# A change to a kernel

A Trainium2 kernel in raw Bass. Each change is traced through the code before it is run; then its result is given, and at the end why.

## The inputs

From the reference program:

~~~python
D_MODEL = 1024
BATCH = 1
SEQ = 512
DEPTH = 2
A_HEADS = 8
A_HEAD_DIM = 64
A_V_DIM = 2 * A_HEAD_DIM
A_WIDTH = A_HEADS * A_V_DIM
B_HEADS = 8
B_QK_DIM = 64
B_V_DIM = 128
B_WIDTH = B_HEADS * B_V_DIM
CONV_WIDTH = 4
CHUNK = 64
Q_BLOCK = 128
ROPE_THETA = 10000.0
EPS = 1e-6
NEG_INIT = -1e30
SPLITS = (
    A_HEADS * 2 * A_HEAD_DIM,
    A_HEADS * 2 * A_HEAD_DIM,
    A_WIDTH,
    A_WIDTH,
    2 * B_HEADS * B_QK_DIM,
    B_WIDTH,
    B_HEADS,
    B_HEADS,
    B_WIDTH,
    B_WIDTH,
    D_MODEL,
    D_MODEL,
)
D_IN = sum(SPLITS)
RET_HEADS = 4
RET_QK_DIM = 128
RET_V_DIM = 256
RET_CHUNK = 128
SB_HEADS = 8
SB_HEAD_DIM = 128
SB_BLOCK = 128
D_FF = 4 * D_MODEL
ROPE_BASE = 10000.0
NORM_EPS = 1e-6
GN_EPS = 1e-5
RET_QK = RET_HEADS * RET_QK_DIM
RET_V = RET_HEADS * RET_V_DIM
SB_W = SB_HEADS * SB_HEAD_DIM
IN_SIZES = (RET_QK, RET_QK, RET_V, RET_V, SB_W, SB_W, SB_W, D_MODEL, D_MODEL)
D_IN_2 = RET_QK * 2 + RET_V * 2 + SB_W * 3 + D_MODEL * 2
def setup_inputs(seed=0):
    out = dict(first_inputs(seed))
    for name, value in second_inputs(seed + 1).items():
        if name != "x":
            out[name + "_2"] = value
    return out
def setup_inputs(seed=0):
    import zlib
    import numpy as np
    out = dict(_drawn_inputs(seed))
    spreads = {}
    factors = {'q_norm_g': 6.205,
     'k_norm_g': 5.398,
     'attn_norm_g': 3.233,
     'conv_b': 5.672,
     'igate_b': 64.0,
     'mlstm_norm_g': 7.953,
     'g_mix_2': 2.984,
     'g_final_2': 7.397,
     'g_mlp_2': 3.921}
    for name, (base, spread) in spreads.items():
        noise = np.random.default_rng([zlib.crc32(name.encode()), seed]).standard_normal(out[name].shape)
        drawn = base * np.exp(spread * noise) if base else spread * noise
        out[name] = __import__('jax').numpy.asarray(drawn.astype(out[name].dtype))
    for name, factor in factors.items():
        out[name] = (out[name] * factor).astype(out[name].dtype)
    return out
~~~

## The kernel

This version passes the check below. Parts that the changes do not touch are left out, as marked.

~~~python
import math
from contextlib import ExitStack, contextmanager
import numpy as np
import concourse.bass as bass
from concourse import mybir
F32 = mybir.dt.float32
F32R = mybir.dt.float32r
BF16 = mybir.dt.bfloat16
I32 = mybir.dt.int32
ACT = mybir.ActivationFunctionType
ALU = mybir.AluOpType
AX_X = mybir.AxisListType.X
P = 128
D = 1024
S = 512
DEPTH = 2
KT = D // P
TB = S // P
# ... lines 19 to 22 left out
B_HEADS, B_DK, B_DV = 8, 64, 128
AQ, AK, AV, AZ, BQK, BV, BO, BZ, GA1, GB1 = (KT * i for i in range(10))
GATES = 6 * D
R_HEADS, R_DK, R_DV = 4, 128, 256
# ... lines 27 to 29 left out
SOFF = [0, 512, 1024, 896]
# ... lines 31 to 34 left out
RING = 4
# ... lines 36 to 101 left out
    def at(self, name, more=0, div=1, times=1):
        v = (self.n.get(name, 0) + more) // div * times
        for reg, per in self.terms:
            k = per.get(name, 0)
            assert k % div == 0, (name, k, div)
            if k:
                v = reg * (k // div * times) + v
        return v
# ... lines 110 to 142 left out
class Memory:
    def __init__(self, nc, ctx):
# ... lines 145 to 257 left out
        self.va0 = place.put("va0", [P, TB, B_DV + 4])
        self.va1 = place.put("va1", [P, TB, B_DV + 4])
        self.e0 = place.put("e0", [P, TRI])
        self.hs = place.put("hs", [P, TB, B_DV])
        self.h_sq = place.put("h_sq", [P, TB, B_DV])
# ... lines 263 to 266 left out
        self.row = place.put("row", [P, 2, S])
# ... lines 268 to 278 left out
        self.rvT0 = place.put("rvT0", [P, S])
        self.rvT1 = place.put("rvT1", [P, S])
        self.rv_hi = place.put("rv_hi", [P, TB, R_DV], F32R)
        self.dec = place.put("dec", [P, S])
        self.rg0 = place.put("rg0", [P, S])
        self.rg1 = place.put("rg1", [P, S])
        self.stq_lo = place.put("stq_lo", [P, S], F32R)
        self.sv_lo = place.put("sv_lo", [P, TB, S_DH], F32R)
        self.rv_lo = place.put("rv_lo", [P, TB, R_DV], F32R)
        self.sw_hi = place.put("sw_hi", [P, TRI], F32R)
        low = place.cursor
        self.sw_lo = place.put("sw_lo", [P, TRI], F32R)
        place = Region(nc, low, o_rest)
        self.rq_cos = place.put("rq_cos", [P, S])
        self.rk_cos = place.put("rk_cos", [P, S])
        place = Region(nc, o_u + 4 * S * 4, o_rest)
        self.ro = place.put("ro", [P, TB, R_DV])
        place = Region(nc, o_u + 8 * S * 4, o_rest)
        self.left = place.put("left", [P, TRI])
        place = Region(nc, o_a, o_w)
        self.up_hi = place.put("up_hi", [P, 16, S], F32R)
        self.up_lo = place.put("up_lo", [P, 16, S], F32R)
        place = Region(nc, o_u, o_rest)
        self.m0 = place.put("m0", [P, S])
        self.m1 = place.put("m1", [P, S])
        self.mm0 = place.put("mm0", [P, S])
        self.mm1 = place.put("mm1", [P, S])
        place = Region(nc, o_u, o_rest)
        self.yq_lo = place.put("yq_lo", [P, S], F32R)
        self.yk_lo = place.put("yk_lo", [P, S], F32R)
        self.yq_hi = place.put("yq_hi", [P, S], F32R)
        self.yk_hi = place.put("yk_hi", [P, S], F32R)
        place = Region(nc, o_u + 4 * S * 4, o_rest)
        self.rq_lo = place.put("rq_lo", [P, S], F32R)
        self.rk_lo = place.put("rk_lo", [P, S], F32R)
        self.rq_hi = place.put("rq_hi", [P, S], F32R)
        self.rk_hi = place.put("rk_hi", [P, S], F32R)
        self.va, self.e = [self.va0, self.va1], [self.e0, self.e1]
        self.rvT, self.rg = [self.rvT0, self.rvT1], [self.rg0, self.rg1]
        self.m, self.mm = [self.m0, self.m1], [self.mm0, self.mm1]
        self.bank = [ctx.enter_context(nc.psum_tensor(f"bank{i}", [P, 512], F32)) for i in range(8)]
SEMAPHORES = """
raw_in0 raw_in1 raw_in2 raw_in3 acc_free0 acc_free1 split out_ready out_done used w_step pv_done h_ready
misc_free xn_ready xT_done sq_ready ss_done vT_ready vT_done qk_ready scores_done rows_begun score1_done a_ready p_ready turned
v_ready aT_ready on_ready oT_done wif_ready gates_done rows_ready erow_ready pe_step rowsT_done row_in
hs_ready row_out bqk_ready bs_done bvT_ready bvT_done bw_ready bv_ready bpv_done bon_ready boT_done sk_ready
z_done svT_ready svT_done om_ready w_ready wT_done sw_hi_ready sw_ready sv_ready so_free so_done rvT_ready rvT_done rqk_ready
rs_done rw_ready rv_ready rpv_done ro_ready roT_done branch_a branch_b u_ready col_in ident_in masks_ready up_ready
act_step x_done gain_in rms_ready h_hi_ready prm_in rstd_ready max_ready o_rstd_ready f_in row_ln_ready
rows_m_ready bsig_ready pcol_ready e_ready b_rstd_ready gate_ready og_ready sA_ready sB_ready mask_in
pos_in angles_ready sin_ready lam_sum lam_exp rot_q_in rot_k_in sig_ready yq_ready yk_ready zg_ready table_in
# ... lines 330 to 336 stand in the diff
    with ctx:
        m = Memory(nc, ctx)
        rows = nc.dram_tensor("rows", (B_HEADS // 2, 2 * S), F32, kind="Internal").ap()
        s = {name: ctx.enter_context(nc.semaphore(name)) for name in SEMAPHORES}
        x_in = [s[f"x_in{b}"] for b in range(TB)]
        raw_in = [s[f"raw_in{i}"] for i in range(RING)]
        acc_free = [s["acc_free0"], s["acc_free1"]]
        acc = [m.bank[0], m.bank[1]]
# ... lines 345 to 351 stand in the diff
        order = (3, 2, 1, 0)
        halves = ((3, 2), (1, 0))
        turn = [m.bank[2][:, 0:512], m.bank[4][:, 0:384], m.bank[6][:, 0:384]]
        pairs = ((1, 3), (3, 2), (2, 1), (0, 0))
        pv = m.bank[3]
        xb = [m.bank[2 + i] for i in range(TB)]
        turned = [[m.bank[6], m.bank[2]], [misc, m.bank[3]], [m.bank[6], m.bank[4]], [m.bank[3], m.bank[2]]]
        angles_turned, rows_turned = m.bank[5], m.bank[2]
        x_rows = t["x"].rearrange("b (t p) d -> p (b t) d", p=P)
        block = ctx.enter_context(nc.Block())
        @block.sync
        def _(sp):
            at = Place(sp)
            def panel(w, l, n):
                slot = at.slot(RING)
                sp.wait_ge(s["used"], at.at("panel", 1))
                sp.dma_start(m.raw[:, slot], t[w][bass.ds(l, 1), bass.ds(n, 1)].squeeze(0).squeeze(0)
                             ).then_inc(raw_in[slot], 16)
                at.add("panel")
            def merge(l, gates, ga, gb, wa, wb):
                with at.loop(KT, panel=4) as n:
                    panel(gates, l, n + ga)
                    panel(gates, l, n + gb)
                    panel(wa, l, n)
                    panel(wb, l, n)
            def project(l, w):
                with at.loop(2, panel=4) as c:
                    for q in range(KT // 2):
                        panel(w, l, c * (KT // 2) + q)
            for b in range(2):
                sp.dma_start(m.x[:, b], x_rows[:, b]).then_inc(x_in[b], 16)
            with at.loop(DEPTH, panel=PANELS_L1) as l:
                panel("w_in", l, AQ)
                panel("w_in", l, AK)
                panel("w_in", l, AV)
                with at.loop(A_HEADS - 1, panel=4) as i:
                    panel("w_in", l, i + (AQ + 1))
                    panel("w_in", l, i + (AK + 1))
                    panel("w_in", l, i + (AV + 1))
                    panel("w_in", l, i + AZ)
                panel("w_in", l, AZ + A_HEADS - 1)
                with at.loop(B_HEADS // 2, panel=8) as j:
                    panel("w_in", l, j + BQK)
                    panel("w_in", l, j + (BQK + B_HEADS // 2))
                    panel("w_in", l, j * 2 + BV)
                    panel("w_in", l, j * 2 + (BV + 1))
                    for a in range(2):
                        panel("w_in", l, j * 2 + (BO + a))
                        panel("w_in", l, j * 2 + (BZ + a))
                merge(l, "w_in", GA1, GB1, "w_out_a", "w_out_b")
                project(l, "w_o")
# ... lines 403 to 433 left out
        def _(pool):
            at = Place(pool)
            def split_panel():
# ... lines 437 to 439 left out
                for half in range(2):
                    w = slice(half * 512, half * 512 + 512)
# ... lines 442 to 451 left out
        def _(pe):
# ... lines 453 to 455 left out
            def product(dst, hi, lo, rhs_hi, rhs_lo, first, last, **more):
                nc.tensor.matmul(dst, hi, rhs_lo, start=first, stop=False, **more)
                nc.tensor.matmul(dst, lo, rhs_hi, start=False, stop=False, **more)
                return nc.tensor.matmul(dst, hi, rhs_hi, start=False, stop=last, **more)
            def gemm(x_hi, x_lo):
# ... lines 461 to 464 left out
                for k in range(KT):
                    if k == KT // 2:
                        pe.wait_ge(s["split"], at.at("panel", times=2) + 2)
                    w = slice(k * P, k * P + P)
                    mm = product(acc[c][:], m.w_hi[:, slot, w], m.w_lo[:, slot, w], x_hi[:, k], x_lo[:, k],
# ... lines 470 to 473 left out
            def first_panels():
                slots = [(at.n.get("panel", 0) + i) % RING for i in range(2)]
                banks = [acc[(at.n.get("acc", 0) + i) % 2] for i in range(2)]
                def half(i, tok):
                    for k in range(KT):
                        w = slice(k * P, k * P + P)
                        mm = product(banks[i][:, tok], m.w_hi[:, slots[i], w], m.w_lo[:, slots[i], w],
                                     m.h_hi[:, k, tok], m.h_lo[:, k, tok], k == 0, k == KT - 1)
                    return mm
                early, late = slice(0, 2 * P), slice(2 * P, S)
# ... lines 484 to 498 left out
            def project(x_hi, x_lo, tiles, ready, before, last):
                count = tiles // 2
                held = HELD if last else 1
                def part(q, b):
                    slot, tok = (at.n.get("panel", 0) + q) % RING, slice(b * P, b * P + P)
                    for k in range(2):
                        w = slice(k * 512, k * 512 + 512)
                        kt = 2 * q + k
                        mm = product(xb[b][:], x_hi[:, kt, tok], x_lo[:, kt, tok], m.w_hi[:, slot, w],
                                     m.w_lo[:, slot, w], kt == 0, kt == tiles - 1)
                    return mm
                for q in range(count - held):
                    pe.wait_ge(s["split"], at.at("panel", q + 1, times=2))
                    pe.wait_ge(s[ready], before + (2 * q + 2))
                    for b in range(TB):
                        if q == 0:
                            pe.wait_ge(s["x_done"], at.at("xb", times=TB) + (TB + b + 1))
                        mm = part(q, b)
                    mm.then_inc(s["used"], 1)
                for b in range(TB):
                    for q in range(count - held, count):
# ... lines 520 to 522 left out
                        mm = part(q, b)
# ... lines 524 to 534 left out
            def turn_block(b):
# ... lines 536 to 538 left out
                elif b > 1:
# ... lines 540 to 563 left out
            def scores():
                pe.wait_ge(s["qk_ready"], at.at("a", 1, times=2))
                pe.wait_ge(s["on_ready"], at.at("a", 1))
                for both in pairs:
                    if both[1] == 1:
                        pe.wait_ge(s["score1_done"], at.at("a", 1))
                    for part in range(3):
                        for k, qb in enumerate(both):
                            r = slice(64 * k, 64 * k + 64)
                            tok, keys = slice(qb * P, qb * P + P), slice(0, (qb + 1) * P)
                            q = m.q_lo if part == 1 else m.q_hi
                            key = m.k_lo if part == 0 else m.k_hi
                            mm = nc.tensor.matmul(sq[k][qb], q[r, tok], key[r, keys], start=part == 0, stop=part == 2)
                            if part == 2 and both == pairs[0] and k == 0:
                                mm.then_inc(s["score1_done"], 1)
                            elif part == 2 and both in pairs[1:] and (k, qb) in ((0, 3), (1, 1), (1, 0)):
                                mm.then_inc(s["scores_done"], 1)
            def weight_turns(g):
                pe.wait_ge(s["a_ready"], at.at("a", times=TB) + (1, 2, 4)[g])
                start = QOFF[groups[g][0]]
                for qb in groups[g]:
                    for sb in range(qb + 1):
                        o = QOFF[qb] + sb * P
                        mm = nc.tensor.transpose(turn[g][:, o - start:o - start + P], m.p0[:, o:o + P], m.ident[:])
                mm.then_inc(s["turned"], 1)
            def values(g):
                if g == 0:
                    pe.wait_ge(s["v_ready"], at.at("a", 1))
                    pe.wait_ge(s["max_ready"], at.at("a", times=TB) + TB)
                pe.wait_ge(s["aT_ready"], at.at("a", times=len(groups)) + (g + 1))
                for qb in groups[g]:
                    for sb in range(qb + 1):
                        o = QOFF[qb] + sb * P
                        mm = nc.tensor.matmul(pv[:, qb * P:qb * P + P], m.p1[:, o:o + P], m.v[:, sb],
                                              start=sb == 0, stop=sb == qb)
                if g == len(groups) - 1:
                    mm.then_inc(s["pv_done"], 1)
            def output_turns():
                pe.wait_ge(s["on_ready"], at.at("a", 2))
                misc_bank()
                turn4(misc, lambda b: m.o_sb[:, b]).then_inc(s["oT_done"], 1)
            def h_gemm():
                gemm(m.h_hi, m.h_lo)
            def gate_rows():
                pe.wait_ge(s["wif_ready"], at.at("layer", 1))
                misc_bank()
                for k in range(KT):
                    mm = product(misc[0:16, :], m.wif_hi[:, k], m.wif_lo[:, k], m.h_hi[:, k], m.h_lo[:, k],
                                 k == 0, k == KT - 1)
                mm.then_inc(s["gates_done"], 1)
            def row_turns():
                pe.wait_ge(s["rows_ready"], at.at("layer", 1))
                pe.wait_ge(s["erow_ready"], at.at("layer", 1))
                pe.sem_inc(s["pe_step"], 1)
                for i, row in enumerate((m.grow, m.floor)):
                    for b in range(TB):
# ... lines 620 to 647 stand in the diff
                pe.wait_ge(s["bon_ready"], at.at("pair", times=2) + (a + 1))
                misc_bank()
                turn4(misc, lambda b: m.hs[:, b]).then_inc(s["boT_done"], 1)
            def z_scores(a):
                pe.wait_ge(s["sk_lo_ready"], at.at("r", times=2) + (a + 1))
                if a == 0:
                    pe.wait_ge(s["rw_ready"], at.at("r", times=3) + 4)
                for qb in ZORDER:
                    tok, n = slice(qb * P, qb * P + P), (qb + 1) * P
                    more = dict(skip_group_check=True)
                    nc.tensor.matmul(zt[qb], m.stq_hi[:, tok], m.stk_lo[:, 0:n], start=True, stop=False, **more)
                    nc.tensor.matmul(zt[qb][:, qb * P:n], m.ident_b[:], m.mx_b[:], start=False, stop=False, **more)
                    nc.tensor.matmul(zt[qb], m.stq_lo[:, tok], m.stk_hi[:, 0:n], start=False, stop=False, **more)
                    mm = nc.tensor.matmul(zt[qb], m.stq_hi[:, tok], m.stk_hi[:, 0:n], start=False, stop=True, **more)
                    if qb != 2:
                        mm.then_inc(s["z_done"], 1)
            def s_value_turns(a):
                pe.wait_ge(s["svT_ready"], at.at("r", times=2) + (a + 1))
                misc_bank()
                turn4(misc, lambda b: m.svT[:, b * P:b * P + P]).then_inc(s["svT_done"], 1)
            def stick_turns(a):
                pe.wait_ge(s["w_ready"], at.at("r", times=2) + (a + 1))
                for sb in (0, 1, 3, 2):
                    for qb in range(sb, TB):
                        o = ZOFF[qb] + sb * P
                        mm = nc.tensor.transpose(st[sb][:, (qb - sb) * P:(qb - sb) * P + P], m.om[:, o:o + P],
                                                 m.ident[:])
                    if sb != 1:
                        mm.then_inc(s["wT_done"], 1)
            def s_values(a):
                pe.wait_ge(s["sw_ready"], at.at("r", times=2) + (a + 1))
                pe.wait_ge(s["sv_ready"], at.at("r", times=2) + (a + 1))
                pe.wait_ge(s["so_free"], at.at("r", times=2) + (a + 1))
                for sb in range(TB):
                    n = S - sb * P
                    w = slice(SOFF[sb], SOFF[sb] + n)
                    mm = product(m.bank[5][:, sb * P:S], m.sv_hi[:, sb], m.sv_lo[:, sb], m.sw_hi[:, w],
                                 m.sw_lo[:, w], sb == 0, sb == TB - 1)
                mm.then_inc(s["so_done"], 1)
            def r_value_turns(half):
                pe.wait_ge(s["rvT_ready"], at.at("r", times=2) + (half + 1))
                misc_bank()
                turn4(misc, lambda b: m.rvT[half][:, b * P:b * P + P]).then_inc(s["rvT_done"], 1)
            def r_scores():
                pe.wait_ge(s["rqk_ready"], at.at("r", 1, times=2))
                pe.wait_ge(s["bank2_free"], at.at("r", 1))
                for sb in reversed(range(TB)):
                    keys, tok = slice(sb * P, sb * P + P), slice(sb * P, S)
                    mm = product(st[sb], m.rk_hi[:, keys], m.rk_lo[:, keys], m.rq_hi[:, tok], m.rq_lo[:, tok],
                                 True, True)
                mm.then_inc(s["rs_done"], 1)
            def r_values():
                pe.wait_ge(s["rv_ready"], at.at("r", 1, times=2))
                for qb in range(TB):
# ... lines 702 to 704 left out
                    for sb in range(qb + 1):
                        w = SOFF[sb] + (qb - sb) * P
                        mm = product(m.bank[5 + qb // 2][:, o:o + R_DV], m.sw_hi[:, w:w + P], m.sw_lo[:, w:w + P],
                                     m.rv_hi[:, sb], m.rv_lo[:, sb], sb == 0, sb == qb)
                mm.then_inc(s["rpv_done"], 1)
            def r_output_turns(half):
# ... lines 711 to 713 left out
                turn4((misc, m.bank[2])[half], lambda b: m.ro[:, b, half * P:half * P + P]).then_inc(s["roT_done"], 1)
# ... lines 715 to 719 left out
                    gemm(m.a_hi, m.a_lo)
                    pe.wait_ge(s["branch_b"], at.at("merge", 1, times=KT))
                    gemm(m.b_hi, m.b_lo)
                at.add("merge")
            def project_merged():
                for c in range(2):
                    project(m.u_hi, m.u_lo, KT, "u_ready", at.at("merge", -1, times=KT) + 1, c == 1)
            pe.wait_ge(s["ident_in"], 16)
            pe.wait_ge(s["angles_ready"], 1)
            turn4(angles_turned, lambda b: m.angles[:, b].rearrange("p r f -> p (r f)")).then_inc(s["angT_done"], 1)
            turn_block(0)
            turn_block(1)
            pe.sem_inc(s["used"], RING - 2)
            with at.loop(DEPTH, panel=PANELS_L1, acc=PANELS_L1 - PANELS_D, xb=2, norm=1, layer=1, merge=1,
                         a=A_HEADS, pair=B_HEADS // 2, misc=PE_MISC_L1):
                first_panels()
                pe.wait_ge(s["masks_ready"], 5)
                group_sum(0, 0)
                h_gemm()
                group_sum(1, 0)
                value_turns(0)
                gate_rows()
                with at.loop(A_HEADS - 1, panel=4, acc=4, a=1, misc=4):
                    scores()
                    h_gemm()
                    h_gemm()
                    group_sum(0, 1)
                    for g in range(len(groups)):
                        weight_turns(g)
                    h_gemm()
                    group_sum(1, 1)
                    for g in range(len(groups)):
                        values(g)
                    value_turns(1)
                    h_gemm()
                    output_turns()
                    at.add("a")
                scores()
                h_gemm()
                h_gemm()
                h_gemm()
                for g in range(len(groups)):
                    weight_turns(g)
                h_gemm()
                for g in range(len(groups)):
                    values(g)
                h_gemm()
                output_turns()
                row_turns()
                at.add("a")
                at.add("layer")
# ... lines 771 to 781 stand in the diff
                    h_gemm()
                    m_output_turns(1)
                    at.add("pair")
                with at.loop(B_HEADS // 2 - 1, panel=8, acc=8, pair=1, misc=4):
                    pair_of_heads()
                    for _ in range(4):
                        h_gemm()
                pair_of_heads()
                merge()
                project_merged()
            with at.loop(DEPTH, panel=PANELS_L2, acc=PANELS_L2 - PANELS_D - 2 * PANELS_DOWN, xb=6, norm=2,
                         merge=1, r=R_HEADS, half=2, misc=PE_MISC_L2):
                def attention_turn(first):
                    if first:
                        first_panels()
                    else:
                        h_gemm()
                        h_gemm()
                    h_gemm()
                    h_gemm()
                    r_value_turns(0)
                    h_gemm()
                    r_value_turns(1)
                    r_scores()
                    h_gemm()
                    r_values()
                    z_scores(0)
                    h_gemm()
                    h_gemm()
                    s_value_turns(0)
                    stick_turns(0)
                    h_gemm()
                    s_values(0)
                    z_scores(1)
                    h_gemm()
                    h_gemm()
                    s_value_turns(1)
                    stick_turns(1)
                    h_gemm()
                    s_values(1)
                    r_output_turns(0)
                    r_output_turns(1)
                    at.add("r")
                attention_turn(True)
                with at.loop(R_HEADS - 1, panel=12, acc=12, r=1, misc=5):
                    attention_turn(False)
                merge()
                project_merged()
                for f in range(2):
                    if f == 0:
                        first_panels()
# ... lines 833 to 843 left out
        def _(act):
            at = Place(act)
            activation = nc.scalar.activation
            def own(ins):
                ins.then_inc(s["act_step"], at.add("own"))
# ... lines 849 to 940 left out
            def qk_out(which, dst, sq_buf):
# ... lines 942 to 944 left out
                act.sem_inc(s["qk_copied"], 1)
# ... lines 946 to 962 left out
            def exponentials():
                for j, qb in enumerate(order):
                    act.wait_ge(s["max_ready"], at.at("a", times=TB) + (j + 1))
                    w = slice(QOFF[qb], QOFF[qb] + (qb + 1) * P)
                    for k, p in enumerate((m.p0, m.p1)):
                        i = 2 * qb + k
                        ins = activation(p[:, w], p[:, w], ACT.Exp, bias=m.sm[:, 20 + i:21 + i], scale=-1.0,
                                         accum_out=m.sm[:, 28 + i:29 + i])
                    ins.then_inc(s["p_ready"], 1)
# ... lines 972 to 975 left out
            def head_rstd():
                act.wait_ge(s["pv_done"], at.at("a", 2))
                for b in range(TB):
                    ins = activation(m.o_sq[:, b], pv[:, b * P:b * P + P], ACT.Square,
                                     scale=m.sm[:, 36 + 2 * b:37 + 2 * b], accum_out=m.sm[:, 48 + b:49 + b])
                own(ins)
                inv_sqrt(m.sm[:, 52:56], m.sm[:, 48:52], 1.0 / A_DV, m.col[:, 2:3], s["o_rstd_ready"])
            def sigmoid_out(dst, ready, free):
                c = panel_done()
                ins = activation(dst[:], acc[c][:], ACT.Sigmoid)
                if free:
                    own(ins)
                    act.sem_inc(acc_free[c], 1)
                    act.sem_inc(ready, 1)
                else:
                    ins.then_inc(ready, 1)
# ... lines 992 to 1006 left out
            def m_sigmoid(src, dst, ready_src):
                act.wait_ge(ready_src, at.at("pair", 1))
                activation(dst[:], src[:], ACT.Sigmoid).then_inc(s["bsig_ready"], 1)
            def m_decays(a):
                act.wait_ge(s["diag_ready"], at.at("pair", times=2) + (a + 1))
                act.wait_ge(s["pcol_ready"], at.at("pair", 1))
                for sb in range(TB):
                    bias, o = m.pcol[:, a, sb:sb + 1], SOFF[sb]
                    ins = activation(m.e[a][:, o:o + P], m.row_diag[:, a, sb * P:sb * P + P], ACT.Exp, bias=bias)
                    if sb < TB - 1:
                        ins = activation(m.e[a][:, o + P:o + S - sb * P], m.row[:, a, (sb + 1) * P:S], ACT.Exp,
                                         bias=bias)
                ins.then_inc(s["e_ready"], 1)
            def m_values_out(a):
                act.wait_ge(s["bvT_done"], at.at("pair", times=2) + (a + 1))
                own(activation(m.va[a][:, :, 0:B_DV], misc[:].rearrange("p (b e) -> p b e", e=P), ACT.Copy))
                act.sem_inc(s["misc_free"], 1)
                act.sem_inc(s["bv_ready"], 1)
            def m_rstd(a):
                act.wait_ge(s["hs_ready"], at.at("pair", times=2) + (a + 2))
                for b in range(TB):
                    ins = activation(m.h_sq[:, b], m.hs[:, b], ACT.Square, accum_out=m.sm[:, 68 + b:69 + b])
                own(ins)
                inv_sqrt(m.sm[:, 72:76], m.sm[:, 68:72], 1.0 / B_DV, m.col[:, 2:3], s["b_rstd_ready"])
            def m_o_gate(a):
                act.wait_ge(s["gate_ready"], at.at("pair", times=2) + (a + 1))
                sigmoid_out(m.og, s["og_ready"], free=True)
            def stick_kept(a):
                for i, (o, n) in enumerate(ST_BANKS):
                    act.wait_ge(s["z_done"], at.at("r", times=6) + (3 * a + i + 1))
                    activation(m.om[:, o:o + n], m.bank[2 + i][:, 0:n], ACT.Sigmoid,
                               scale=-1.0).then_inc(s["om_ready"], 1)
            def stick_weights_high(a):
                for i, (o, n) in enumerate(ST_BANKS):
                    act.wait_ge(s["wT_done"], at.at("r", times=6) + (3 * a + i + 1))
                    activation(m.sw_hi[:, o:o + n], m.bank[2 + i][:, 0:n], ACT.Copy).then_inc(s["sw_hi_ready"], 1)
# ... lines 1043 to 1045 left out
            def r_weights_high():
                for i, (o, n) in enumerate(ST_BANKS):
                    act.wait_ge(s["rom_ready"], at.at("r", times=3) + (i + 1))
                    activation(m.sw_hi[:, o:o + n], m.om[:, o:o + n], ACT.Copy).then_inc(s["rw_hi_ready"], 1)
            def r_qk_out(dst):
                c = panel_done()
                own(activation(dst[:], acc[c][:], ACT.Copy))
                act.sem_inc(s["rqk_copied"], 1)
# ... lines 1054 to 1081 left out
            with at.loop(DEPTH, panel=PANELS_L1, acc=PANELS_L1 - PANELS_D, norm=1, proj=1, layer=1, a=A_HEADS,
                         pair=B_HEADS // 2, u=KT, own=ACT_L1) as l:
# ... lines 1084 to 1130 left out
                def pair_of_heads():
# ... lines 1132 to 1141 left out
                    at.add("pair")
# ... lines 1143 to 1145 left out
                with at.loop(B_HEADS // 2 - 1, panel=8, acc=8, pair=1, own=ACT_B) as j:
# ... lines 1147 to 1220 left out
        def _(dve):
            at = Place(dve)
            tt, ts, stt = nc.vector.tensor_tensor, nc.vector.tensor_scalar, nc.vector.scalar_tensor_tensor
            for name, credit in (("misc_free", 1), ("on_ready", 1), ("hs_ready", 1),
# ... lines 1225 to 1227 left out
            def own(ins):
                ins.then_inc(s["dve_step"], at.add("own"))
# ... lines 1230 to 1247 left out
            def h_low(b):
                for j in range(2):
                    dve.wait_ge(s["h_hi_ready"], at.at("norm", times=KT) + (2 * b + j + 1))
                    tiles, tok = slice(j * TB, j * TB + TB), slice(b * P, b * P + P)
                    ins = tt(m.h_lo[:, tiles, tok], turned[b][j][:].rearrange("p (k t) -> p k t", t=P),
                             m.h_hi[:, tiles, tok].bitcast(F32), ALU.subtract)
                    if turned[b][j] is misc:
                        own(ins)
                        dve.sem_inc(s["misc_free"], 1)
                        dve.sem_inc(s["h_ready"], 1)
                    else:
                        ins.then_inc(s["h_ready"], 1)
# ... lines 1260 to 1311 left out
            def cosines(which, ahead):
                dve.wait_ge(s["qk_copied"], at.at("a", ahead, times=2) + (which + 1))
# ... lines 1314 to 1327 left out
            def maxima(i, ahead):
# ... lines 1329 to 1332 left out
                for k, p in enumerate((m.p0, m.p1)):
                    ins = nc.vector.tensor_tensor_reduce(
                        p[:, QOFF[qb]:QOFF[qb] + (qb + 1) * P], sq[k][qb], m.mq_row[:, (TB - 1 - qb) * P:],
                        op0=ALU.add, op1=ALU.min, scale=m.sm[:, 84 + 2 * qb + k:85 + 2 * qb + k], scalar=-BIG_NEG,
                        accum_out=m.sm[:, 20 + 2 * qb + k:21 + 2 * qb + k])
                ins.then_inc(s["max_ready"], 1)
            def combine(half):
                dve.wait_ge(s["p_ready"], at.at("a", times=TB) + 2 * (half + 1))
                lo = halves[half][1]
                sums, inverse = m.sm[:, 28 + 2 * lo:32 + 2 * lo], m.sm[:, 36 + 2 * lo:40 + 2 * lo]
                own(nc.vector.reciprocal(inverse, sums))
                own(stt(m.sm[:, 44 + lo:46 + lo], sums.rearrange("p (b k) -> p b k", k=2)[:, :, 0],
                        m.prm[:, NEG_LAMBDA:NEG_LAMBDA + 1], inverse.rearrange("p (b k) -> p b k", k=2)[:, :, 1],
                        ALU.mult, ALU.mult))
                for qb in halves[half]:
                    w = slice(QOFF[qb], QOFF[qb] + (qb + 1) * P)
                    stt(m.p0[:, w], m.p1[:, w], m.sm[:, 44 + qb:45 + qb], m.p0[:, w], ALU.mult,
                        ALU.add).then_inc(s["a_ready"], 1)
            def masked(ahead):
                dve.wait_ge(s["pv_done"], at.at("a", ahead + 1))
                dve.wait_ge(s["rstd_ready"], at.at("a", ahead, times=2) + 1)
                for i in range(TB):
                    maxima(i, ahead)
            def weights():
                for half in range(2):
                    combine(half)
            def head_normalised():
                dve.wait_ge(s["o_rstd_ready"], at.at("a", 1))
                own(tt(m.sm[:, 56:60].unsqueeze(2), m.sm[:, 52:56].unsqueeze(2),
                       m.sm[:, 36:44].rearrange("p (b k) -> p b k", k=2)[:, :, 0:1], ALU.mult))
                tt(m.o_sb[:], pv[:].rearrange("p (b e) -> p b e", e=P),
                   m.sm[:, 56:60].unsqueeze(2).to_broadcast([P, TB, P]), ALU.mult).then_inc(s["on_ready"], 1)
            def head_gate():
                dve.wait_ge(s["sig_ready"], at.at("a", 1))
                c = take_panel()
                own(tt(m.sz[:], acc[c][:], m.sg[:], ALU.mult))
                dve.sem_inc(acc_free[c], 1)
            def head_gated():
                dve.wait_ge(s["oT_done"], at.at("a", 1))
                own(stt(m.sz[:], misc[:], m.prm[:, G_A_SCALED:G_A_SCALED + 1], m.sz[:], ALU.mult, ALU.mult))
                dve.sem_inc(s["misc_free"], 1)
            def head_branch(k):
                head_gated()
                split(tile(m.a_hi, k), tile(m.a_lo, k), m.sz[:], s["branch_a"])
            def convolve(y, kt, ready):
                c = panel_done()
                a = acc[c]
                w = [m.prm[:, bass.ds(kt + (CONV_W + KT * tap), 1)] for tap in range(A_TAPS)]
                own(ts(y[:], a[:], w[A_TAPS - 1], m.prm[:, bass.ds(kt + CONV_B, 1)], ALU.mult, ALU.add))
                for tap in range(A_TAPS - 2, -1, -1):
                    d = A_TAPS - 1 - tap
                    own(stt(y[:, d:], a[:, :S - d], w[tap], y[:, d:], ALU.mult, ALU.add))
                dve.sem_inc(acc_free[c], 1)
# ... lines 1386 to 1399 stand in the diff
                own(ins)
                own(stt(mag, den, -1.0, den, ALU.mult, ALU.max))
                own(tt(mag, mag, m.ecol[:, bass.ds(j * 2 + a, 1)].squeeze(1), ALU.max))
                own(nc.vector.reciprocal(den, mag))
                for k in range(2):
                    ins = tt(m.hs[:, 2 * k:2 * k + 2], outs[k][:, :, 0:B_DV],
                             den[:, 2 * k:2 * k + 2].unsqueeze(2).to_broadcast([P, 2, B_DV]), ALU.mult)
                ins.then_inc(s["hs_ready"], 1)
            def m_normalised(a):
                dve.wait_ge(s["b_rstd_ready"], at.at("pair", times=2) + (a + 1))
                tt(m.hs[:], m.hs[:], m.sm[:, 72:76].unsqueeze(2).to_broadcast([P, TB, B_DV]),
                   ALU.mult).then_inc(s["bon_ready"], 1)
            def m_gate(a):
                dve.wait_ge(s["zg_ready"], at.at("pair", times=2) + (a + 1))
                take_panel()
                c = take_panel()
                own(tt(m.gate[:], acc[c][:], m.zg[:], ALU.mult))
                dve.sem_inc(acc_free[c], 1)
                dve.wait_ge(s["og_ready"], at.at("pair", times=2) + (a + 1))
                own(tt(m.gate[:], m.gate[:], m.og[:], ALU.mult))
                dve.sem_inc(s["gate_ready"], 1)
            def m_branch(j, a):
                dve.wait_ge(s["boT_done"], at.at("pair", times=2) + (a + 1))
                own(stt(m.gate[:], misc[:], m.prm[:, G_B:G_B + 1], m.gate[:], ALU.mult, ALU.mult))
                dve.sem_inc(s["misc_free"], 1)
                split(tile(m.b_hi, j * 2 + a), tile(m.b_lo, j * 2 + a), m.gate[:], s["branch_b"])
            def merge():
                with at.loop(KT, panel=4, acc=4, u=1, own=4) as n:
                    dve.wait_ge(s["sA_ready"], at.at("u", 1))
                    take_panel()
                    take_panel()
                    c = panel_done()
                    own(tt(m.sig_a[:], acc[c][:], m.sig_a[:], ALU.mult))
                    dve.sem_inc(acc_free[c], 1)
                    dve.wait_ge(s["sB_ready"], at.at("u", 1))
                    c = panel_done()
                    own(tt(m.sig_b[:], acc[c][:], m.sig_b[:], ALU.mult))
                    dve.sem_inc(acc_free[c], 1)
                    own(tt(m.sig_a[:], m.sig_a[:], m.sig_b[:], ALU.add))
                    split(tile(m.u_hi, n), tile(m.u_lo, n), m.sig_a[:], s["u_ready"])
                    at.add("u")
            def stick_query_low(a):
                dve.wait_ge(s["stq_ready"], at.at("r", times=2) + (a + 1))
                c = take_panel()
                own(stt(m.stq_lo[:], acc[c][:], S_DH ** -0.5, m.stq_hi[:].bitcast(F32), ALU.mult, ALU.subtract))
                dve.sem_inc(acc_free[c], 1)
            def stick_key_low(a):
                dve.wait_ge(s["sk_ready"], at.at("r", times=2) + (a + 1))
                c = take_panel()
                own(stt(m.stk_lo[:], acc[c][:], 1.0, m.stk_hi[:].bitcast(F32), ALU.mult, ALU.subtract))
# ... lines 1450 to 1479 left out
            def stick_weights_low(a):
                for i, (o, n) in enumerate(ST_BANKS):
                    dve.wait_ge(s["sw_hi_ready"], at.at("r", times=6) + (3 * a + i + 1))
                    ins = tt(m.sw_lo[:, o:o + n], m.bank[2 + i][:, 0:n], m.sw_hi[:, o:o + n].bitcast(F32),
                             ALU.subtract)
                ins.then_inc(s["sw_ready"], 1)
            def r_values_low(half):
                dve.wait_ge(s["rv_hi_ready"], at.at("r", times=2) + (half + 1))
                w = slice(half * P, half * P + P)
# ... lines 1489 to 1492 left out
            def stick_branch(i, a):
                dve.wait_ge(s["so_done"], at.at("r", times=2) + (a + 1))
                hi, lo = tile(m.b_hi, i * 2 + a), tile(m.b_lo, i * 2 + a)
                own(ts(hi, m.bank[5][:], 1.0, None, ALU.mult))
                own(tt(lo, m.bank[5][:], hi.bitcast(F32), ALU.subtract))
                dve.sem_inc(s["so_free"], 1)
                dve.sem_inc(s["branch_b"], 1)
            def r_cosines(which, dst):
                dve.wait_ge(s["rqk_copied"], at.at("r", times=2) + (which + 1))
# ... lines 1502 to 1507 left out
            def r_weights():
                dve.wait_ge(s["rs_done"], at.at("r", 1))
                dve.wait_ge(s["dec_in"], at.at("r", 1, times=16))
                for sb in (0, 1, 3, 2):
                    n = S - sb * P
                    ins = tt(m.om[:, SOFF[sb]:SOFF[sb] + n], st[sb], m.dec[:, 0:n], ALU.mult)
                    if sb != 1:
                        ins.then_inc(s["rom_ready"], 1)
            def r_weights_low():
                for i, (o, n) in enumerate(ST_BANKS):
                    dve.wait_ge(s["rw_hi_ready"], at.at("r", times=3) + (i + 1))
                    tt(m.sw_lo[:, o:o + n], m.om[:, o:o + n], m.sw_hi[:, o:o + n].bitcast(F32),
                       ALU.subtract).then_inc(s["rw_ready"], 1)
            def r_statistics():
                dve.wait_ge(s["rpv_done"], at.at("r", 1))
                for b in range(TB):
                    ins = nc.vector.bn_stats(m.sm[:, 12 + 6 * b:18 + 6 * b],
                                             m.bank[5 + b // 2][:, (b % 2) * R_DV:(b % 2) * R_DV + R_DV])
                own(ins)
                dve.sem_inc(s["stats_step"], 1)
                for b in range(TB):
                    ins = nc.vector.bn_aggr(m.sm[:, 56 + 2 * b:58 + 2 * b], m.sm[:, 12 + 6 * b:18 + 6 * b])
                ins.then_inc(s["var_ready"], 1)
            def r_normalised():
                dve.wait_ge(s["r_rstd_ready"], at.at("r", 1))
                for b in range(TB):
                    ins = ts(m.ro[:, b], m.bank[5 + b // 2][:, (b % 2) * R_DV:(b % 2) * R_DV + R_DV],
                             m.sm[:, 56 + 2 * b:57 + 2 * b], m.sm[:, 64 + b:65 + b], ALU.subtract, ALU.mult)
                ins.then_inc(s["ro_ready"], 1)
# ... lines 1537 to 1541 left out
            def r_branch(i, half):
                dve.wait_ge(s["roT_done"], at.at("r", times=2) + (half + 1))
                own(tt(m.rg[half][:], (misc, m.bank[2])[half][:], m.rg[half][:], ALU.mult))
# ... lines 1545 to 1549 left out
            for b in range(TB):
                ins = ts(m.ang[:, b * 32:b * 32 + 32], m.col[:, 8:40], m.posf[:, b:b + 1], None, ALU.mult)
            own(ins)
# ... lines 1553 to 1585 left out
            with at.loop(DEPTH, panel=PANELS_L1, acc=PANELS_L1 - PANELS_D, norm=1, proj4=2, layer=1, a=A_HEADS,
                         pair=B_HEADS // 2, u=KT, own=DVE_L1):
# ... lines 1588 to 1613 left out
                for va in m.va:
                    nc.vector.memset(va[:, :, B_DV:B_DV + 1], 1.0)
# ... lines 1616 to 1620 left out
                def columns_of_pair(j):
                    ts(m.pcol[:], m.gcol[:, bass.ds(j * 2, 2)], 1.0, None, ALU.mult).then_inc(s["pcol_ready"], 1)
                def diagonals():
                    dve.wait_ge(s["row_in"], at.at("pair", 1, times=16))
                    for a in range(2):
                        tt(m.row_diag[:, a], m.row[:, a], m.ms_b[:], ALU.add).then_inc(s["diag_ready"], 1)
                def queries_and_keys():
                    take_panel()
                    take_panel()
                    dve.wait_ge(s["bsig_ready"], at.at("pair", times=2) + 1)
                    own(stt(m.yq[:], m.yq[:], B_DK ** -0.5, m.sgq[:], ALU.mult, ALU.mult))
                    dve.wait_ge(s["bsig_ready"], at.at("pair", times=2) + 2)
                    own(tt(m.yk[:], m.yk[:], m.sgk[:], ALU.mult))
                    split(m.yq_hi[:], m.yq_lo[:], m.yq[:], s["bqk_ready"])
                    split(m.yk_hi[:], m.yk_lo[:], m.yk[:], s["bqk_ready"])
                def pair_of_heads(j):
# ... lines 1637 to 1646 left out
                    at.add("pair")
# ... lines 1648 to 1655 left out
                with at.loop(B_HEADS // 2 - 1, panel=8, acc=8, pair=1, own=DVE_B) as j:
# ... lines 1657 to 1717 left out
def lay_out(inputs):
# ... lines 1719 to 1733 left out
    gates = slice(GATES, GATES + 2 * B_HEADS)
# ... lines 1735 to 1760 left out
~~~

## The check

Each version is built for the chip and then run in the instruction-level simulator with its race detector on. The run must end, and the outputs must be finite and agree with the reference within bounds. A version can fail by a data race, a semaphore race, a deadlock, NaN or inf, wrong values, a read of memory that it has not written, or a refusal by the build. The simulator fills memory that was never written with NaN and refuses most reads of bytes that still belong to an earlier tile.

## Change 1, to the kernel above

~~~diff
--- before.py
+++ after.py
@@ -330,7 +330,7 @@
 dec_in rotq2_in rotk2_in rsig_ready var_ready r_rstd_ready up_sq_ready gfin_in dve_step stats_step x_in0 x_in1
 x_in2 x_in3 xb_done bank2_free diag_ready stq_ready sk_lo_ready sv_hi_ready
 rv_hi_ready angT_done
-rom_ready rw_hi_ready qk_copied rqk_copied
+score2_done rom_ready rw_hi_ready qk_copied rqk_copied
 """.split()
 def program(nc, t, out):
     ctx = ExitStack()
@@ -345,7 +345,10 @@
         misc = m.bank[7]
         st = [m.bank[2][:, 0:512], m.bank[3][:, 0:384], m.bank[4][:, 0:256], m.bank[3][:, 384:512]]
         zt = [m.bank[3][:, 384:512], m.bank[4][:, 0:256], m.bank[3][:, 0:384], m.bank[2][:, 0:512]]
-        mst = [m.bank[4][:, 0:512], m.bank[5][:, 0:384], m.bank[6][:, 0:256], m.bank[5][:, 384:512]]
+        mst = [[m.bank[4 - 2 * a][:, 0:512], m.bank[5 - 2 * a][:, 0:384], m.bank[6][:, 256 * a:256 * a + 256],
+                m.bank[5 - 2 * a][:, 384:512]] for a in range(2)]
+        mpairs = ((2, 0), (0, 1), (1, 3), (3, 2))
+        mpv = [[m.bank[4 - 2 * a + k][:, 0:2 * (B_DV + 4)] for k in range(2)] for a in range(2)]
         sq = [[m.bank[4 + k][:, 384:512], m.bank[6][:, 256 * k:256 * k + 256], m.bank[4 + k][:, 0:384],
                m.bank[2 + k][:, 0:512]] for k in range(2)]
         groups = ((3,), (2,), (0, 1))
@@ -620,28 +623,36 @@
                         mm = nc.tensor.transpose(rows_turned[:, (i * TB + b) * 8:(i * TB + b) * 8 + 8],
                                                  row[:, b * P:b * P + P], m.ident[0:8, 0:8])
                 mm.then_inc(s["rowsT_done"], 1)
-            def m_scores(a):
-                if a == 0:
-                    pe.wait_ge(s["bqk_ready"], at.at("pair", 1, times=2))
-                r = slice(64 * a, 64 * a + 64)
-                for sb in range(TB):
-                    keys, tok = slice(sb * P, sb * P + P), slice(sb * P, S)
-                    mm = product(mst[sb], m.yk_hi[r, keys], m.yk_lo[r, keys], m.yq_hi[r, tok], m.yq_lo[r, tok],
-                                 True, True)
-                mm.then_inc(s["bs_done"], 1)
+            def m_scores():
+                pe.wait_ge(s["bqk_ready"], at.at("pair", 1, times=2))
+                pe.wait_ge(s["pcol_ready"], at.at("pair", 1))
+                pe.wait_ge(s["hs_ready"], at.at("pair", times=2) + 1)
+                for both in mpairs:
+                    if both == mpairs[-1]:
+                        pe.wait_ge(s["score2_done"], at.at("pair", 1))
+                    for part in range(3):
+                        for a, sb in enumerate(both):
+                            r = slice(64 * a, 64 * a + 64)
+                            keys, tok = slice(sb * P, sb * P + P), slice(sb * P, S)
+                            key = m.yk_lo if part == 1 else m.yk_hi
+                            q = m.yq_lo if part == 0 else m.yq_hi
+                            mm = nc.tensor.matmul(mst[a][sb], key[r, keys], q[r, tok], start=part == 0, stop=part == 2)
+                            if part == 2 and both == mpairs[0] and a == 0:
+                                mm.then_inc(s["score2_done"], 1)
+                            elif part == 2 and both == mpairs[-1]:
+                                mm.then_inc(s["bs_done"], 1)
             def m_value_turns(a):
                 pe.wait_ge(s["bvT_ready"], at.at("pair", times=2) + (a + 1))
                 misc_bank()
                 turn4(misc, lambda b: m.vTb[:, b * P:b * P + P]).then_inc(s["bvT_done"], 1)
             def m_values(a):
-                pe.wait_ge(s["hs_ready"], at.at("pair", times=2) + (a + 1))
                 pe.wait_ge(s["bw_ready"], at.at("pair", times=2) + (a + 1))
                 pe.wait_ge(s["bv_ready"], at.at("pair", times=2) + (a + 1))
                 for qb in range(TB):
                     o = (qb % 2) * (B_DV + 4)
                     for sb in range(qb + 1):
                         w = SOFF[sb] + (qb - sb) * P
-                        mm = nc.tensor.matmul(m.bank[2 + qb // 2][:, o:o + B_DV + 1], m.e[a][:, w:w + P],
+                        mm = nc.tensor.matmul(mpv[a][qb // 2][:, o:o + B_DV + 1], m.e[a][:, w:w + P],
                                               m.va[a][:, sb, 0:B_DV + 1], start=sb == 0, stop=sb == qb)
                 mm.then_inc(s["bpv_done"], 1)
             def m_output_turns(a):
@@ -771,11 +782,10 @@
                 def pair_of_heads():
                     h_gemm()
                     m_value_turns(0)
-                    m_scores(0)
+                    m_scores()
                     m_value_turns(1)
                     h_gemm()
                     m_values(0)
-                    m_scores(1)
                     h_gemm()
                     m_output_turns(0)
                     m_values(1)
@@ -1386,14 +1396,14 @@
                 dve.sem_inc(ready, 1)
             def m_weights(a):
                 dve.wait_ge(s["e_ready"], at.at("pair", times=2) + (a + 1))
-                dve.wait_ge(s["bs_done"], at.at("pair", times=2) + (a + 1))
+                dve.wait_ge(s["bs_done"], at.at("pair", 1, times=2))
                 for sb in range(TB):
                     w = slice(SOFF[sb], SOFF[sb] + S - sb * P)
-                    ins = tt(m.e[a][:, w], mst[sb], m.e[a][:, w], ALU.mult)
+                    ins = tt(m.e[a][:, w], mst[a][sb], m.e[a][:, w], ALU.mult)
                 ins.then_inc(s["bw_ready"], 1)
             def m_output(j, a):
                 dve.wait_ge(s["bpv_done"], at.at("pair", times=2) + (a + 1))
-                outs = [m.bank[2 + k][:, 0:2 * (B_DV + 4)].rearrange("p (b e) -> p b e", e=B_DV + 4) for k in range(2)]
+                outs = [mpv[a][k].rearrange("p (b e) -> p b e", e=B_DV + 4) for k in range(2)]
                 den, mag = m.sm[:, 56:60], m.sm[:, 60:64]
                 for k in range(2):
                     ins = nc.vector.tensor_copy(den[:, 2 * k:2 * k + 2], outs[k][:, :, B_DV])
~~~

### Trace

1. Hunks, in order.
   - `SEMAPHORES` gains `score2_done`.
   - `mst` becomes one list per head. Head 0 has bank 4 [0:512], bank 5 [0:384], bank 6 [0:256], bank 5 [384:512]. Head 1 has bank 2 [0:512], bank 3 [0:384], bank 6 [256:512], bank 3 [384:512].
   - `mpairs` is new. `mpv` puts head 0's outputs in banks 4 and 5, and head 1's in banks 2 and 3.
   - `m_scores()` does both heads at once, with waits on `bqk_ready`, `pcol_ready`, `hs_ready` and `score2_done`.
   - `m_values` loses its `hs_ready` wait and writes `mpv[a]`.
   - `pair_of_heads` on PE calls `m_scores()` once.
   - `m_weights` waits for both `bs_done` increments and reads `mst[a]`; `m_output` reads `mpv[a]`.

2. Names and shapes. `score2_done` is listed, so `s["score2_done"]` exists. The score widths for sb 0..3 are 512, 384, 256 and 128, and each slice of `mst[a]` has that width. Each lies in one bank, at most 2 KiB. In `m_values`, o is 0 or 132, so the last column used is 132+129 = 261, inside the 264 of `mpv`. `outs` rearranges 264 into 2 by 132, as before.

3. Arithmetic of the split product. The old `product` gave hi·rhs_lo, lo·rhs_hi, hi·rhs_hi with key stationary. In the new code part 0 takes `yk_hi` and `yq_lo`, part 1 takes `yk_lo` and `yq_hi`, and part 2 takes hi and hi. These are the same three terms, with `start=part == 0` and `stop=part == 2`. The operands start at partition 0 or 64 with 64 rows, as in `scores()`.

4. Do two row tiles meet in one bank? The Trainium skill's PSUM page says two TensorE writes from different row tiles of one tiling mode into one bank and quadrant collide. Running `mpairs` as (head 0 sb, head 1 sb):
   - (2,0): head 0 in bank 6, head 1 in bank 2.
   - (0,1): bank 4 and bank 3.
   - (1,3): bank 5 and bank 3.
   - (3,2): bank 5 and bank 6.
   
   Bank 3 is always head 1 and bank 5 always head 0, so a late neighbour in either is the same row tile. Only bank 6 changes row tile, between the first pair and the last. Before the last, `pe.wait_ge(s["score2_done"], at.at("pair", 1))` requires the completion of head 0's part 2 in the first pair. One increment per trip meets p+1: 1 on trip 0, 2 on trip 1, 4 on the layer's last trip. The increment is issued before the wait, so there is no self-deadlock.

5. Does a `start` flag wipe an open accumulation? The skill says it clears the written-bits of the whole bank over the quadrants, not data. In bank 3, sb 1 closes its part 2 before sb 3's part 0 is issued. Bank 5 does the same with sb 1 then sb 3. In bank 6 head 0's group is complete before head 1's opens. The three interleaved parts of a pair lie in two different banks. No group is open at a clear.

6. `bs_done` counts. The two part-2 matmuls of (3,2) each increment, giving 2 per pair. The wait is 2(p+1): 2, 4, ..., 8 in a layer, so both row tiles must report. The skill's tensor engine page says matmuls complete in program order, so the earlier pairs' scores are down too. `m_weights(0)` now waits for both heads' scores; PE issues all of them without needing anything from `m_weights`, so no cycle arises.

7. Reuse of banks 2 to 6 from the previous pair. `hs_ready` has credit 1 and two increments per pair. The wait 2p+1 is 1 on trip 0, 3 on trip 1 and 7 on trip 3, so every earlier `m_output` has finished reading. Its reads of bank 4/5 (head 0) and 2/3 (head 1) are covered. Bank 6 was last read by `m_weights(1)`, and PE met `bw_ready` for it in `m_values(1)`. On PE, the previous `m_output_turns(1)` already waited for `bon_ready`, which follows `hs_ready`, so the new wait cannot block for ever.

8. The removed `hs_ready` wait in `m_values`. For a=1 it kept head 0's outputs from being overwritten while DVE read them. Now head 0's are in banks 4 and 5 and head 1 writes banks 2 and 3.
   - `m_values(0)` writes banks 4 and 5 after `bw_ready` 2p+1, that is, after `m_weights(0)` read them. `m_weights(1)`, perhaps still running, reads banks 2, 3 and 6 only.
   - `m_values(1)` writes banks 2 and 3 after `bw_ready` 2p+2, when `m_weights(1)` is done.
   - The SBUF tile `hs` is rewritten by `m_output(1)` only after `bpv_done` 2p+2, whose matmuls are issued on PE after `m_output_turns(0)`, its reader.

9. First trip, bank 2. `row_turns` leaves `rows_turned` there, and head 1's sb 0 scores now overwrite it earlier than `m_values` used to. The new `pcol_ready` wait stands after `columns_of_pair`, which reads `m.gcol`. The copies out of `rows_turned` are in lines left out, so whether `ecol` also leaves before `pcol_ready` is not visible; `gcol` must. Bank 3 held `pv`: `output_turns` waited for `on_ready`, the last reader's increment. Bank 4 and 6 turns were released through `aT_ready`.

10. Can `pcol_ready` deadlock? ACT's `m_decays` needs it before `e_ready`, and `m_weights(0)` needs `e_ready`; so DVE issues it before any weight work. It would hang only if DVE put work needing later PE products ahead of `columns_of_pair`. Nothing printed does so; the call order itself is left out.

11. Score operands. Head 1's scores moved ahead of `m_values(0)` but read `yk` and `yq` after both `bqk_ready` increments, the same as head 0. The next pair's splits rewrite them on DVE after `m_weights` met `bs_done` 2(p+1). That closes the overwrite.

12. After the loop `project` writes banks 2 to 5; the last `m_output_turns(1)` on PE came after `bon_ready`, behind both heads' reads. Nothing is left pending there.

13. Weighing. No fault appears in the printed lines. The riskiest new access is head 1's sb 2 write into bank 6, closed by the `score2_done` wait, followed by head 1's first write into bank 2 over `rows_turned`, guarded by the `pcol_ready` wait with the copies unseen. The forecast is that the version passes.

Verdict before the run: it passes the check (chance of passing: 86 in 100).

### Result

The version passed the check. It also gave the right result on a Trainium2 chip.

## Why change 1 passed

A near version failed with a data race:

~~~text
PsumBankConflict: PSUM bank conflict (core 0): PE WRITE(bank6) and the earlier PE WRITE(bank6) both use PSUM bank 6, partitions 0-31, and nothing orders them: the earlier instruction is PE instruction #1481 and engine PE is only synchronized with PE instructions through #1436. PSUM collision: two Tensor Engine matmuls from different row tiles (stationary operands at SBUF partitions 0 and 64, tiling mode 64x128) write the same PSUM bank quadrant (partitions 0-127 and 0-127) without ordering. The PE array runs different row tiles of one tiling mode concurrently; on trn2 this is NRT error 1004 (PSUM_COLLISION) at 4 or more fp32 columns per matmul and silently wrong sums at 1-2 columns.
[cut]
~~~

From that version to this one:

~~~diff
--- before.py
+++ after.py
@@ -331,5 +331,5 @@
 x_in2 x_in3 xb_done bank2_free diag_ready stq_ready sk_lo_ready sv_hi_ready
 rv_hi_ready angT_done
-rom_ready rw_hi_ready qk_copied rqk_copied
+score2_done rom_ready rw_hi_ready qk_copied rqk_copied
 """.split()
 def program(nc, t, out):
@@ -348,5 +348,5 @@
         mst = [[m.bank[4 - 2 * a][:, 0:512], m.bank[5 - 2 * a][:, 0:384], m.bank[6][:, 256 * a:256 * a + 256],
                 m.bank[5 - 2 * a][:, 384:512]] for a in range(2)]
-        mpairs = ((0, 0), (1, 1), (2, 3), (3, 2))
+        mpairs = ((2, 0), (0, 1), (1, 3), (3, 2))
         mpv = [[m.bank[4 - 2 * a + k][:, 0:2 * (B_DV + 4)] for k in range(2)] for a in range(2)]
         sq = [[m.bank[4 + k][:, 384:512], m.bank[6][:, 256 * k:256 * k + 256], m.bank[4 + k][:, 0:384],
@@ -629,4 +629,6 @@
                 pe.wait_ge(s["hs_ready"], at.at("pair", times=2) + 1)
                 for both in mpairs:
+                    if both == mpairs[-1]:
+                        pe.wait_ge(s["score2_done"], at.at("pair", 1))
                     for part in range(3):
                         for a, sb in enumerate(both):
@@ -636,5 +638,7 @@
                             q = m.yq_lo if part == 0 else m.yq_hi
                             mm = nc.tensor.matmul(mst[a][sb], key[r, keys], q[r, tok], start=part == 0, stop=part == 2)
-                            if part == 2 and both == mpairs[-1]:
+                            if part == 2 and both == mpairs[0] and a == 0:
+                                mm.then_inc(s["score2_done"], 1)
+                            elif part == 2 and both == mpairs[-1]:
                                 mm.then_inc(s["bs_done"], 1)
             def m_value_turns(a):
@@ -1393,5 +1397,5 @@
             def m_weights(a):
                 dve.wait_ge(s["e_ready"], at.at("pair", times=2) + (a + 1))
-                dve.wait_ge(s["bs_done"], at.at("pair", times=2) + (a + 1))
+                dve.wait_ge(s["bs_done"], at.at("pair", 1, times=2))
                 for sb in range(TB):
                     w = slice(SOFF[sb], SOFF[sb] + S - sb * P)
~~~

The weak place is bank 6, the only score bank shared by both heads: `m.bank[6][:, 256 * a:256 * a + 256]`. Head 0 uses operand rows 0 to 63 and head 1 rows 64 to 127, which are different row tiles. The rule comes from the PSUM skill page and the message alike: different row tiles of one tiling mode must not write one bank and quadrant unordered. Disjoint columns do not help.

In the near version `mpairs` was `((0, 0), (1, 1), (2, 3), (3, 2))`. Head 0 wrote bank 6 in the third pair, head 1 in the fourth, with no wait between. The message reports PE writes to bank 6 from stationary operands at partitions 0 and 64, with nothing ordering them. It names one instruction id but not both; the pair is likely these two sets of matmuls.

The passing version moves head 0's sb 2 into the first pair. Its last matmul there does `mm.then_inc(s["score2_done"], 1)`, and PE waits before the last pair with `pe.wait_ge(s["score2_done"], at.at("pair", 1))`. Banks 2 and 3 are only head 1's and banks 4 and 5 only head 0's, so no other score bank changes row tile.

The near version's `bs_done` wait also differed; what that alone would do was not run.

The trace in hindsight. The forecast was right. Step 4 decided it: it mapped all four pairs to banks, found that only bank 6 changes row tile, and closed it with `score2_done`. Recounted, the `hs_ready` waits 1, 3 and 7 and the `bs_done` waits 2 to 8 hold for the first layer's four pairs. Steps 9, 10 and 11 lean on left-out lines: the copies out of `rows_turned`, the DVE call order, and the place of the next pair's splits. The passing run settles these for the simulator. The chip's right result agrees with it, without proving each order.

To carry over. When matmuls of one tiling mode with stationary operands at partitions 0 and 64 are interleaved on trn2, list the PSUM bank and quadrants of each one and check that any bank and quadrant passing from one row tile to the other has a completion wait or an explicit drain between the two writes, even for disjoint columns.
